# A change to a kernel

A Trainium2 kernel in Tile. Each change is traced through the code before it is run; then its result is given, and at the end why.

## The inputs

From the reference program:

~~~python
D_MODEL = 1024
BATCH = 1
SEQ = 1024
DEPTH = 2
N_MIXERS = 2
N_ATTN_LAYERS = (DEPTH + 1) // 2
N_SGU_LAYERS = DEPTH // 2
N_HEADS = 16
N_KV_HEADS = 4
HEAD_DIM = 64
Q_PER_KV = N_HEADS // N_KV_HEADS
WINDOW = 128
BLOCK = 128
Q_DIM = N_HEADS * HEAD_DIM
KV_DIM = N_KV_HEADS * HEAD_DIM
QKV_DIM = Q_DIM + 2 * KV_DIM
ALIBI_MAX_BIAS = 8.0
CHUNK = 128
SGU_HALF = 3 * D_MODEL
N_SGU_GROUPS = 8
SGU_GROUP_DIM = SGU_HALF // N_SGU_GROUPS
D_FF = 2816
CONV_WIDTH = 3
EPS = 1e-6
kernel_name = "hybrid_swa_sgu_convffn_trunk"
_drawn_inputs = setup_inputs
def setup_inputs(seed: int = 0) -> dict:
    key = jax.random.key(seed)
    ks = jax.random.split(key, 24)
    f32 = jnp.float32
    def nrm(k, shape, scale):
        return jax.random.normal(k, shape, f32) * scale
    nA, nB = N_ATTN_LAYERS, N_SGU_LAYERS
    return {
        "x": nrm(ks[0], (BATCH, SEQ, D_MODEL), 1.0),
        "attn_w_qkv": nrm(ks[1], (nA, D_MODEL, QKV_DIM), D_MODEL ** -0.5),
        "attn_b_qkv": nrm(ks[2], (nA, QKV_DIM), 0.02),
        "attn_sinks": nrm(ks[3], (nA, N_HEADS), 1.0),
        "attn_w_o": nrm(ks[4], (nA, Q_DIM, D_MODEL), Q_DIM ** -0.5),
        "attn_b_o": nrm(ks[5], (nA, D_MODEL), 0.02),
        "sgu_w_in": nrm(ks[6], (nB, D_MODEL, 2 * SGU_HALF), D_MODEL ** -0.5),
        "sgu_ln_g": 1.0 + nrm(ks[7], (nB, SGU_HALF), 0.05),
        "sgu_ln_b": nrm(ks[8], (nB, SGU_HALF), 0.02),
        "sgu_w_s": nrm(ks[9], (nB, N_SGU_GROUPS, CHUNK, CHUNK), CHUNK ** -0.5),
        "sgu_b_s": 1.0 + nrm(ks[10], (nB, N_SGU_GROUPS, CHUNK), 0.05),
        "sgu_w_out": nrm(ks[11], (nB, SGU_HALF, D_MODEL), SGU_HALF ** -0.5),
        "ffn_w_in": nrm(ks[12], (DEPTH, D_MODEL, 2 * D_FF), D_MODEL ** -0.5),
        "ffn_conv_w": nrm(ks[13], (DEPTH, CONV_WIDTH, D_FF), CONV_WIDTH ** -0.5),
        "ffn_conv_b": nrm(ks[14], (DEPTH, D_FF), 0.02),
        "ffn_w_out": nrm(ks[15], (DEPTH, D_FF, D_MODEL), D_FF ** -0.5),
        "norm_mix_pre": 1.0 + nrm(ks[16], (DEPTH, D_MODEL), 0.05),
        "norm_mix_post": 1.0 + nrm(ks[17], (DEPTH, D_MODEL), 0.05),
        "norm_ffn_pre": 1.0 + nrm(ks[18], (DEPTH, D_MODEL), 0.05),
        "norm_ffn_post": 1.0 + nrm(ks[19], (DEPTH, D_MODEL), 0.05),
    }
def setup_inputs(seed=0):
    import zlib
    import numpy as np
    out = dict(_drawn_inputs(seed))
    spreads = {}
    factors = {'sgu_ln_g': 3.713, 'sgu_ln_b': 21.816, 'ffn_conv_b': 3.548, 'sgu_b_s': 4.823}
    for name, (base, spread) in spreads.items():
        noise = np.random.default_rng([zlib.crc32(name.encode()), seed]).standard_normal(out[name].shape)
        drawn = base * np.exp(spread * noise) if base else spread * noise
        out[name] = __import__('jax').numpy.asarray(drawn.astype(out[name].dtype))
    for name, factor in factors.items():
        out[name] = (out[name] * factor).astype(out[name].dtype)
    return out
~~~

## The kernel

This version passes the check below. Parts that the changes do not touch are left out, as marked.

~~~python
from collections import deque
from contextlib import ExitStack
import concourse.bass as bass
import concourse.tile as tile
from concourse import mybir
from concourse.masks import make_identity
from concourse._compat import with_exitstack
F32 = mybir.dt.float32
F32R = mybir.dt.float32r
AF = mybir.ActivationFunctionType
ALU = mybir.AluOpType
P = 128
D = 1024
S = 1024
KC = D // P
NT = S // P
HALF = 512
NHEAD = 16
QD = 1024
KVD = 256
HD = 64
SGH = 3072
NG = 8
DFF = 2816
EPS = 1e-6
NEG = -1.0e30
PLAIN_FFN = 1
PLAIN_V = 1
@with_exitstack
def trunk_kernel(
    ctx: ExitStack,
    tc: tile.TileContext,
    x, w_qkv, b_qkv, sinks, w_o, b_o,
    sw_in, ln_g, ln_b, w_s, b_s, sw_out,
    fw_in, conv_w, conv_b, fw_out,
    n_mix_pre, n_mix_post, n_ffn_pre, n_ffn_post,
    out,
):
    nc = tc.nc
    x = x[0]
    out = out[0]
    const = ctx.enter_context(tc.tile_pool(name="const", bufs=1))
    hp = ctx.enter_context(tc.tile_pool(name="hp", bufs=1))
    accp = ctx.enter_context(tc.tile_pool(name="accp", bufs=NT))
    rawp = ctx.enter_context(tc.tile_pool(name="rawp", bufs=2))
    wp = ctx.enter_context(tc.tile_pool(name="wp", bufs=8))
    tap = ctx.enter_context(tc.tile_pool(name="tap", bufs=8))
    work = ctx.enter_context(tc.tile_pool(name="work", bufs=3))
    xnp = ctx.enter_context(tc.tile_pool(name="xnp", bufs=4))
    gainp = ctx.enter_context(tc.tile_pool(name="gainp", bufs=1))
    tiny = ctx.enter_context(tc.tile_pool(name="tiny", bufs=4))
    dram = ctx.enter_context(tc.tile_pool(name="dram", bufs=1, space=bass.MemoryType.DRAM))
    psum = ctx.enter_context(tc.tile_pool(name="psum", bufs=4, space=bass.MemoryType.PSUM))
    pso = ctx.enter_context(tc.tile_pool(name="pso", bufs=2, space=bass.MemoryType.PSUM))
    pst = ctx.enter_context(tc.tile_pool(name="pst", bufs=2, space=bass.MemoryType.PSUM))
    def mm_bank():
        return psum.tile([P, HALF], F32, name="mm", tag="mm")
    def out_bank():
        return pso.tile([P, HALF], F32, name="ob", tag="ob")
    def tr_bank():
        return pst.tile([P, HALF], F32, name="tb", tag="tb")
    ident = const.tile([P, P], F32, name="ident")
    make_identity(nc, ident)
    mhalf = const.tile([P, NT], F32, name="mhalf")
    nc.gpsimd.memset(mhalf, -0.5)
    def columns(name, rows):
        stage = work.tile([P, D], F32, name="stage", tag="work")
        n = 0
        for r in rows:
            dst = stage[n:n + r.shape[0], :P]
            if len(r.shape) == 3:
                dst = dst.rearrange("r (i d) -> r i d", i=r.shape[1])
            nc.sync.dma_start(out=dst, in_=r)
            n += r.shape[0]
        t = mm_bank()
        nc.tensor.transpose(out=t[:, :n], in_=stage[:n, :P], identity=ident[:n, :n])
        sb = const.tile([P, n], F32, name=name)
        nc.scalar.copy(out=sb, in_=t[:, :n])
        return sb
    cws, lncols = [], []
    def bcast(name, row, n, pool):
        t = pool.tile([P, n], F32, name=name, tag=name)
        nc.sync.dma_start(out=t, in_=row.partition_broadcast(P))
        return t
    def unit(src_aps, shape):
        raw = rawp.tile(shape, F32, name="raw", tag="raw")
        for sl, src in src_aps:
            nc.sync.dma_start(out=raw[sl], in_=src)
        hi = wp.tile(shape, F32R, name="whi", tag="w")
        lo = wp.tile(shape, F32R, name="wlo", tag="w")
        nc.scalar.copy(out=hi, in_=raw)
        nc.vector.tensor_tensor(out=lo, in0=raw, in1=hi.bitcast(F32), op=ALU.subtract)
        return hi, lo
    ALLS = (slice(None),)
    def in_unit(w, col):
        return unit([(ALLS, w[:, col:col + P].rearrange("(c p) n -> p c n", p=P))], [P, KC, P])
    def out_unit(src_aps):
        return unit(src_aps, [P, D])
    def passes(hi, lo, mhi, mlo):
        return ((hi, mhi), (hi, mlo), (lo, mhi))
    def in_proj(wu, h, half, parts=1):
        ps = mm_bank()
        m = HALF // parts
        for i in range(parts):
            cs = slice(i * m, (i + 1) * m)
            n = 0
            for k in range(KC):
                for a, b in passes(*wu, *h[half]):
                    nc.tensor.matmul(ps[:, cs], a[:, k, :], b[:, k, cs], start=n == 0, stop=n == 3 * KC - 1)
                    n += 1
        return ps
    def half_of(i):
        return slice(i * HALF, (i + 1) * HALF)
    def tok(t):
        return slice(t * P, (t + 1) * P)
    def rstd_of(ss, scale, n=1):
        r = tiny.tile([P, n], F32, name="rstd", tag="rstd")
        nc.gpsimd.tensor_scalar(out=r, in0=ss, scalar1=scale, scalar2=EPS, op0=ALU.mult, op1=ALU.add)
        nc.gpsimd.tensor_tensor(out=r, in0=r, in1=mhalf[:, :n], op=ALU.pow)
        return r
    def rms(src, junk):
        ss = tiny.tile([P, 1], F32, name="ss", tag="ss")
        if len(junk.shape) == 3:
            src = src.rearrange("p (k q) -> p k q", q=P)
        nc.scalar.activation(junk, src, AF.Square, accum_out=ss)
        return rstd_of(ss, 1.0 / D)
    def new_half(i):
        return (hp.tile([P, KC, HALF], F32R, name=f"hhi{i}", tag=f"hhi{i}"),
                hp.tile([P, KC, HALF], F32R, name=f"hlo{i}", tag=f"hlo{i}"))
    deferred = deque()
    def poke(keep=0):
        if len(deferred) > keep:
            deferred.popleft()()
    def flush(keep=0):
        while len(deferred) > keep:
            poke(keep)
    def new_xn():
        flush(3)
        return xnp.tile([P, D], F32, name="xn", tag="xn")
    def h_slots(h, t):
        if len(h) == t // 4:
            h.append(new_half(t // 4))
        return [a[:, :, tok(t % 4)] for a in h[t // 4]]
    def pre_norm(xt, xn, g, h, t):
        hhi, hlo = h_slots(h, t)
        r = rms(xt, hlo)
        nc.vector.scalar_tensor_tensor(out=xn, in0=xt, scalar=r, in1=g, op0=ALU.mult, op1=ALU.mult)
        def transposes():
            for q in range(2):
                tp = tr_bank().rearrange("p (k q) -> p k q", q=P)
                ks = slice(4 * q, 4 * q + 4)
                for k in range(4):
                    nc.tensor.transpose(out=tp[:, k, :], in_=xn[:, tok(4 * q + k)], identity=ident)
                nc.scalar.copy(out=hhi[:, ks], in_=tp)
                nc.vector.tensor_tensor(out=hlo[:, ks], in0=tp, in1=hhi.bitcast(F32)[:, ks], op=ALU.subtract)
        deferred.append(transposes)
    class Sub:
        def __init__(self, x_src, x_dst, g_post, g_pre, bias=None):
            self.x_src, self.x_dst = x_src, x_dst
            self.acc = [None] * NT
            self.bias = bias
            self.gpost = bcast("gpost", g_post, D, gainp)
            self.gpre = None if g_pre is None else bcast("gpre", g_pre, D, gainp)
            self.h = []
            self.ss = {}
        def xtile(self, t):
            if self.gpre is not None:
                xt = work.tile([P, D], F32, name="xt", tag="work")
            else:
                if t % 4 == 0:
                    self.xh = [hp.tile([P, 2, D], F32, name="xh", tag=tag) for tag in
                               (("hhi0", "hlo0") if t == 0 else ("hhi1", "hlo1"))]
                xt = self.xh[t // 2 % 2][:, t % 2, :]
            nc.sync.dma_start(out=xt, in_=self.x_src[tok(t), :])
            return xt
        def part(self, chunks, t, nh, ps, begun=False, last=True, y=None, junk=None):
            acc = self.acc[t][:, half_of(nh)]
            n, end = 0, 3 * len(chunks) - 1
            for ahi, alo, whi, wlo in chunks:
                for a, b in passes(ahi, alo, whi, wlo):
                    nc.tensor.matmul(ps, a, b[:, half_of(nh)], start=n == 0 and not begun, stop=n == end,
                                     skip_group_check=begun)
                    n += 1
            nc.vector.tensor_tensor(out=acc, in0=ps, in1=acc, op=ALU.add)
            if last:
                if t not in self.ss:
                    self.ss[t] = tiny.tile([P, 2], F32, name="ss2", tag="ss2")
                src = acc
                if len(junk.shape) == 3:
                    src = acc.rearrange("p (k q) -> p k q", q=P)
                nc.scalar.activation(junk, src, AF.Square, accum_out=self.ss[t][:, nh:nh + 1])
                nc.vector.tensor_tensor(out=y[:, half_of(nh)], in0=acc, in1=self.gpost[:, half_of(nh)], op=ALU.mult)
        def finish(self, t, y, xn=None):
            ss, xt = self.ss[t], self.xtile(t)
            ms = tiny.tile([P, 2], F32, name="ms", tag="ms")
            nc.vector.tensor_scalar(out=ms[:, 0:1], in0=ss[:, 0:1], scalar1=1.0 / D, scalar2=EPS,
                                    op0=ALU.mult, op1=ALU.add)
            nc.vector.scalar_tensor_tensor(out=ms[:, 1:2], in0=ss[:, 1:2], scalar=1.0 / D, in1=ms[:, 0:1],
                                           op0=ALU.mult, op1=ALU.add)
            r = tiny.tile([P, 1], F32, name="rstd", tag="rstd")
            nc.gpsimd.tensor_tensor(out=r, in0=ms[:, 1:2], in1=mhalf[:, :1], op=ALU.pow)
            final = self.gpre is None
            for cs in ([half_of(0), half_of(1)] if final else [slice(0, D)]):
                nc.vector.scalar_tensor_tensor(out=xt[:, cs], in0=y[:, cs], scalar=r, in1=xt[:, cs],
                                               op0=ALU.mult, op1=ALU.add)
                nc.sync.dma_start(out=self.x_dst[tok(t), cs], in_=xt[:, cs])
            if not final:
                pre_norm(xt, xn or new_xn(), self.gpre, self.h, t)
        def add(self, chunks, t, last):
            if self.acc[t] is None:
                self.acc[t] = accp.tile([P, D], F32, name="acc", tag="acc")
                nc.sync.dma_start(out=self.acc[t], in_=self.bias.partition_broadcast(P))
            y = new_xn() if last else None
            for nh in range(2):
                junk = h_slots(self.h, t)[0][:, 4 * nh:4 * nh + 4] if last else None
                self.part(chunks, t, nh, out_bank(), False, last, y, junk)
            if last:
                self.finish(t, y, y)
    def attention(x_src, x_dst, g_in, g_post, g_pre):
        with tc.tile_pool(name="attn", bufs=1) as ap, tc.tile_pool(name="attn2", bufs=2) as ap2, \
                tc.tile_pool(name="aact", bufs=4) as aact:
            h = []
            xts = []
            def load_x(t):
                xt = accp.tile([P, D], F32, name="x0", tag="acc")
                nc.sync.dma_start(out=xt, in_=x_src[tok(t), :])
                xts.append(xt)
            def v_weights(kk):
                return unit([(ALLS, w_qkv[0, half_of(kk), QD + KVD:].rearrange("(c p) n -> p c n", p=P))],
                            [P, 4, KVD])
            load_x(0)
            wv = [v_weights(0)]
            gin = bcast("gpre", g_in, D, gainp)
            pre_norm(xts[0], new_xn(), gin, h, 0)
            wv.append(v_weights(1))
            load_x(1)
            pre_norm(xts[1], new_xn(), gin, h, 1)
            vb = ap.tile([P, KVD], F32, name="vb")
            nc.sync.dma_start(out=vb, in_=b_qkv[0, QD + KVD:].partition_broadcast(P))
            qrow = b_qkv[0, 0:QD].rearrange("(p i r d) -> p r i d", p=2, i=2, r=4)
            cols = columns("att_cols", [b_qkv[0, QD:QD + KVD].rearrange("(c d) -> c d", d=P)] +
                           [qrow[p] for p in range(2)])
            kb = ap.tile([P, 2], F32, name="kb")
            nc.vector.tensor_scalar(out=kb, in0=cols[:, 0:2], scalar1=HD ** -0.5, scalar2=None, op0=ALU.mult)
            sk = bcast("sk", sinks[0], NHEAD, ap)
            dist = ap.tile([P, 2 * P], F32, name="dist")
            nc.gpsimd.iota(dist, pattern=[[-1, 2 * P]], base=P, channel_multiplier=1,
                           allow_small_or_imprecise_dtypes=True)
            nc.gpsimd.affine_select(out=dist, in_=dist, compare_op=ALU.is_ge, fill=-NEG, base=P,
                                    pattern=[[-1, 2 * P]], channel_multiplier=1)
            nc.gpsimd.affine_select(out=dist, in_=dist, compare_op=ALU.is_ge, fill=-NEG, base=-1,
                                    pattern=[[1, 2 * P]], channel_multiplier=-1)
            vt2 = [tap.tile([P, 4, KVD], F32, name="vt", tag="ta") for _ in range(2)]
            vt = [vt2[t // 4][:, t % 4, :] for t in range(NT)]
            def v_proj(t):
                ps = mm_bank()
                hhi, hlo = h[t // 4]
                sl = tok(t % 4)
                n = 0
                for k in range(KC):
                    for a, b in passes(hhi, hlo, *wv[k // 4]):
                        nc.tensor.matmul(ps[:, :KVD], a[:, k, sl], b[:, k % 4, :], start=n == 0, stop=n == 23)
                        n += 1
                nc.vector.tensor_tensor(out=vt[t], in0=ps[:, :KVD], in1=vb, op=ALU.add)
            keys = [[tap.tile([P, S], F32R, name="keys", tag="ta") for _ in range(2)] for _ in range(2)]
            ku, qu = {}, {}
            qs = [tap.tile([P, 2, HALF], F32R, name="qt", tag="ta") for _ in range(2)]
            def side(i):
                return slice(i * HD, (i + 1) * HD)
            def heads(c):
                return 8 * (c // 4) + c % 4, 8 * (c // 4) + 4 + c % 4
            def k_proj(p, half):
                if half == 0:
                    ku[p] = in_unit(w_qkv[0], QD + p * P)
                ps = in_proj(ku[p], h, half)
                kt = ap.tile([P, HALF], F32, name="kt")
                nc.scalar.activation(kt, ps, AF.Identity, bias=kb[:, p:p + 1], scale=HD ** -0.5)
                cs = half_of(half)
                for i in range(2):
                    own, other = side(i), side(1 - i)
                    khi, klo = keys[i]
                    nc.scalar.copy(out=khi[own, cs], in_=kt[own])
                    nc.vector.tensor_tensor(out=klo[own, cs], in0=kt[own], in1=khi.bitcast(F32)[own, cs],
                                            op=ALU.subtract)
                    for z in keys[i]:
                        z = z.bitcast(F32)
                        nc.sync.dma_start(out=z[other, cs], in_=z[own, cs])
            def q_proj(c, half):
                if half == 0:
                    qu[c] = unit([((slice(None), slice(None), slice(i * HD, (i + 1) * HD)),
                                   w_qkv[0, :, hd * HD:(hd + 1) * HD].rearrange("(c p) n -> p c n", p=P))
                                  for i, hd in enumerate(heads(c))], [P, KC, P])
                ps = in_proj(qu[c], h, half)
                lo = ap2.tile([P, HALF], F32R, name="qlo")
                for i in range(2):
                    own, other = side(i), side(1 - i)
                    q = qs[half][:, i, :]
                    nc.scalar.activation(q[own], ps[own], AF.Identity, bias=cols[own, 2 + c:3 + c])
                    nc.vector.scalar_tensor_tensor(out=lo[own], in0=ps[own], scalar=cols[own, 2 + c:3 + c],
                                                   in1=q.bitcast(F32)[own], op0=ALU.add, op1=ALU.subtract)
                    nc.sync.dma_start(out=q.bitcast(F32)[other], in_=lo.bitcast(F32)[own])
            def keys0(b, n):
                return P if 2 * b + n == 0 else 0
            bias, kept = {}, {}
            def scores(c, b):
                p, r = c // 4, c % 4
                if b == 0:
                    bias[c] = ap2.tile([P, 2, 2 * P], F32, name="bias")
                    for i in range(2):
                        nc.vector.tensor_scalar(out=bias[c][:, i, :], in0=dist,
                                                scalar1=-(2.0 ** (-8.0 * (heads(c)[i] + 1) / NHEAD)),
                                                scalar2=None, op0=ALU.mult)
                sp = [tr_bank().rearrange("p (i k) -> p i k", i=2) for _ in range(2)]
                for n in range(2):
                    t = 2 * b + n
                    seen = slice(max(t - 1, 0) * P, (max(t - 1, 0) + 2) * P)
                    for i in range(2):
                        for m, k in enumerate(keys[i]):
                            nc.tensor.matmul(sp[n][:, i, :], qs[b // 2][:, i, tok(t % 4)], k[:, seen],
                                             start=m == 0, stop=m == 1)
                pr = xnp.tile([P, D], F32, name="pr", tag="xn").rearrange("p (i n k) -> p i n k", i=2, n=2)
                mx = tiny.tile([P, 2, 2], F32, name="mx", tag="mx")
                for i in range(2):
                    for n in range(2):
                        k0 = keys0(b, n)
                        nc.vector.tensor_tensor_reduce(
                            out=pr[:, i, n, k0:], in0=sp[n][:, i, :2 * P - k0], in1=bias[c][:, i, k0:],
                            op0=ALU.add, op1=ALU.max, scale=1.0, scalar=NEG, accum_out=mx[:, i, n:n + 1])
                skb = sk[:, 8 * p + r:8 * p + r + 5:4].unsqueeze(2).broadcast_to([P, 2, 2])
                nm = tiny.tile([P, 2, 2], F32, name="nm", tag="nm")
                nc.vector.tensor_tensor(out=mx, in0=mx, in1=skb, op=ALU.max)
                nc.vector.tensor_scalar(out=nm, in0=mx, scalar1=-1.0, scalar2=None, op0=ALU.mult)
                es = tiny.tile([P, 2, 2], F32, name="es", tag="es")
                nc.vector.tensor_tensor(out=es, in0=skb, in1=mx, op=ALU.subtract)
                den = tiny.tile([P, 2, 2], F32, name="den", tag="den")
                nc.scalar.activation(es, es, AF.Exp)
                for i in range(2):
                    for n in range(2):
                        k0 = keys0(b, n)
                        nc.scalar.activation(pr[:, i, n, k0:], pr[:, i, n, k0:], AF.Exp,
                                             bias=nm[:, i, n:n + 1], accum_out=den[:, i, n:n + 1])
                nc.vector.tensor_tensor(out=den, in0=den, in1=es, op=ALU.add)
                nc.vector.reciprocal(out=den, in_=den)
                for i in range(2):
                    for n in range(2):
                        k0 = keys0(b, n)
                        nc.vector.tensor_scalar(out=pr[:, i, n, k0:], in0=pr[:, i, n, k0:],
                                                scalar1=den[:, i, n:n + 1], scalar2=None, op0=ALU.mult)
                return pr
            def values(c, b, pr):
                p = c // 4
                pt = work.tile([P, D], F32, name="pt", tag="work").rearrange("p (n k i q) -> p n k i q", n=2, k=2, i=2)
                for n in range(2):
                    k0 = keys0(b, n) // P
                    tp = mm_bank().rearrange("p (k i q) -> p k i q", k=2, i=2)
                    for kb in range(k0, 2):
                        for i in range(2):
                            nc.tensor.transpose(out=tp[:, kb, i, :], in_=pr[:, i, n, tok(kb)], identity=ident)
                    nc.scalar.copy(out=pt[:, n, k0:], in_=tp[:, k0:])
                po = mm_bank()[:, :2 * P].rearrange("p (n q) -> p n q", n=2)
                steps = [(kb, n, m) for kb, n, m in ((0, 0, 1), (1, 0, 2), (2, 1, 1)) if 2 * b - 1 + kb >= 0]
                for m, (kb, n, w) in enumerate(steps):
                    for i in range(2):
                        own = side(i)
                        probs = pt.rearrange("p n k i q -> p (n k) i q")[:, n + kb:n + kb + w, i, :]
                        vals = vt[2 * b - 1 + kb][:, p * P + i * HD:p * P + (i + 1) * HD]
                        nc.tensor.matmul(po[own, n:n + w], vals, probs, start=m == 0, stop=m == len(steps) - 1,
                                         skip_group_check=True)
                if c % 2 == 0:
                    if b == 0:
                        kept[c] = [wp.tile([P, NT, P], F32R, name="akept", tag="w") for _ in range(2)]
                    ahi, alo = (a[:, 2 * b:2 * b + 2, :] for a in kept[c])
                else:
                    ahi = aact.tile([P, 2, P], F32R, name="ahi", tag="act")
                    alo = aact.tile([P, 2, P], F32R, name="alo", tag="act")
                nc.scalar.copy(out=ahi, in_=po)
                nc.vector.tensor_tensor(out=alo, in0=po, in1=ahi.bitcast(F32), op=ALU.subtract)
                return ahi, alo
            for t in range(2, NT):
                load_x(t)
            def token_tile(t):
                if t + 2 < NT:
                    pre_norm(xts[t + 2], new_xn(), gin, h, t + 2)
                poke()
                v_proj(t)
                if t % 4 == 3:
                    k_proj(0, t // 4)
                    q_proj(0, t // 4)
            first_tiles = (range(NT - 1), (NT - 1,))
            for t in first_tiles[0]:
                token_tile(t)
            cws.extend(columns(f"cw{i}", [conv_w[i].rearrange("k (c d) -> (k c) d", d=P),
                                          conv_b[i].rearrange("(c d) -> c d", d=P)]) for i in range(2))
            lncols.append(columns("lncol", [v[0].rearrange("(c d) -> c d", d=P) for v in (ln_g, ln_b)]))
            sub = Sub(x_src, x_dst, g_post, g_pre, bias=b_o[0])
            items = [(c, b) for c in range(8) for b in range(NT // 2)]
            probs, acts, wo = {}, {}, {}
            LAG = 1
            for i in range(len(items) + LAG + 1):
                if i < len(items):
                    c, b = items[i]
                    if 0 < i < len(first_tiles):
                        for t in first_tiles[i]:
                            token_tile(t)
                    probs[i] = scores(c, b)
                    if c == 3 and b >= 2:
                        k_proj(1, b - 2)
                    if c < 7 and b % 2 == 1:
                        q_proj(c + 1, b // 2)
                j = i - LAG
                if 0 <= j < len(items):
                    acts[j] = values(*items[j], probs.pop(j))
                j -= 1
                if 0 <= j < len(items):
                    c, b = items[j]
                    if b == 0:
                        wo[c] = out_unit([((slice(n * HD, (n + 1) * HD),), w_o[0, hd * HD:(hd + 1) * HD, :])
                                          for n, hd in enumerate(heads(c))])
                    ahi, alo = acts.pop(j)
                    if c % 2 == 0:
                        continue
                    for n in range(2):
                        t = 2 * b + n
                        parts = [(ahi[:, n, :], alo[:, n, :], *wo[c])]
                        if c - 1 in kept:
                            parts.insert(0, tuple(a[:, t, :] for a in kept[c - 1]) + wo[c - 1])
                        sub.add(parts, t, c == 7)
            return sub.h
    H4 = KC // 2
    def sub_(out, a, b, eng=None):
        (eng or nc.vector).tensor_tensor(out=out, in0=a, in1=b, op=ALU.subtract)
    def add_(out, a, b, eng=None):
        (eng or nc.vector).tensor_tensor(out=out, in0=a, in1=b, op=ALU.add)
    class Blocks:
        def __init__(self, h):
            self.h = h
            self.t = {}
        def steps(self):
            (h0, l0), (h1, l1) = self.h
            def f(t):
                return t.bitcast(F32)
            for name, pool, tag in (("T2", tap, "ta"), ("T1", tap, "ta"), ("T3", accp, "acc"), ("T4", accp, "acc")):
                self.t[name] = [[pool.tile([P, 2, HALF], F32R, name=name, tag=tag) for _ in range(2)]
                                for _ in range(2)]
            def split(name, q, t):
                hi, lo = (x[q] for x in self.t[name])
                nc.scalar.copy(out=hi, in_=t)
                sub_(lo, t, f(hi))
            def temp():
                return work.tile([P, 2, HALF], F32, name="tsum", tag="work")
# ... lines 451 to 479 left out
        def __getitem__(self, name):
            if name in self.t:
                hi, lo = self.t[name]
                return lambda k: (hi[k // 2][:, k % 2, :], lo[k // 2][:, k % 2, :])
            half, k0 = {"B11": (0, 0), "B21": (0, H4), "B12": (1, 0), "B22": (1, H4)}[name]
            hi, lo = self.h[half]
            return lambda k: (hi[:, k0 + k, :], lo[:, k0 + k, :])
    TERMS = (("A11", "B11"), ("S2", "T2"), ("A12", "B21"), ("S1", "T1"), ("S3", "T3"), ("S4", "B22"), ("A22", "T4"))
# ... lines 488 to 508 left out
    def pair_unit(w, c0, c1, first=False):
        raws = []
        for col in (c0, c1):
            raw = rawp.tile([P, KC, P], F32, name="raw", tag="raw")
            nc.sync.dma_start(out=raw, in_=w[:, col:col + P].rearrange("(c p) n -> p c n", p=P))
            raws.append(raw)
        sa = xnp.tile([P, 2, H4, P], F32, name="sums", tag="xn")
        sb = xnp.tile([P, 2, H4, P], F32, name="sums", tag="xn")
        def split(src):
            t = wp.tile([P, 2, H4, P], F32R, name="wsum", tag="w")
            nc.scalar.copy(out=t[:, 0], in_=src)
            sub_(t[:, 1], src, t.bitcast(F32)[:, 0])
            return t
# ... lines 522 to 546 left out
    def pair_product(wsum, name, blocks):
        def go(bank, first):
            n = 0
            for k in range(H4):
                for x, y in passes(wsum[:, 0, k, :], wsum[:, 1, k, :], *blocks[name](k)):
                    nc.tensor.matmul(bank, x, y, start=first and n == 0, stop=n == 3 * H4 - 1,
                                     skip_group_check=True)
                    n += 1
        return go
    def pair_chain(ws, blocks, out):
        pu = gainp.tile([P, 2, HALF], F32, name="pu", tag="gpost")
        u2 = gainp.tile([P, 2, HALF], F32, name="u2", tag="gpre")[:, 0]
        a, b, c = out_bank(), mm_bank(), mm_bank()
        yield from chain([pair_product(w, t[1], blocks) for w, t in zip(ws, TERMS)], pu[:, 0], u2, pu[:, 1], a, b, c,
                         out)
    def first_chain(ws, blocks, out, p1):
# ... lines 563 to 570 left out
        u4 = gainp.tile([P, 2, HALF], F32, name="pu", tag="gpost")[:, 0]
        u2 = gainp.tile([P, 2, HALF], F32, name="u2", tag="gpre")[:, 0]
# ... lines 573 to 585 left out
    NPAIR = 6
    AHEAD = 2, 3
    class Group:
        def __init__(self, n, temps, src):
            self.n = n
            self.src = src
            self.A, self.B = [{} for _ in range(n)], [{} for _ in range(n)]
            self.temps = [pool.tile([P, 2, HALF], F32, name="sums", tag=tag) for pool, tag in temps]
        def split(self, src):
            t = wp.tile([P, 2, HALF], F32R, name="osum", tag="w")
            nc.scalar.copy(out=t[:, 0], in_=src)
            sub_(t[:, 1], src, t.bitcast(F32)[:, 0])
            return t
        def operands(self, name, g):
            s1, t2 = (self.temps[g][:, i] for i in range(2))
            x, y = {"P1": ((0, 0), (0, 0)), "P2": ((0, 1), (1, 0)), "P6": ((0, 0), t2), "P5": (s1, (0, 0)),
                    "P7": ((1, 0), (0, 1)), "P3": ((0, 1), (1, 1)), "P4": ((1, 1), (1, 0))}[name]
            return self.A[g][x] if type(x) is tuple else x, self.B[g][y] if type(y) is tuple else y
        def plus(self, dst, src):
            nc.gpsimd.dma_start(out=dst, in_=src, accum_op=ALU.add)
        def sums1(self, g):
            self.plus(self.B[g][0, 0], self.src(g, 0, 1))
            nc.sync.dma_start(out=self.temps[g][:, 1], in_=self.src(g, 1, 1))
        def sums2(self, g):
            A, B, t = self.A[g], self.B[g], self.temps[g]
            self.plus(t[:, 1], B[0, 0])
            sub_(t[:, 0], A[1, 0], A[1, 1])
            sub_(A[1, 0], A[0, 0], A[1, 0])
            sub_(A[0, 0], t[:, 0], A[0, 0])
        def sums3(self, g):
            self.plus(self.B[g][0, 1], self.src(g, 1, 1))
        def sums4(self, g):
            A, B, t = self.A[g], self.B[g], self.temps[g]
            add_(A[0, 1], A[0, 1], A[0, 0])
            self.plus(B[1, 0], t[:, 1])
    class Product:
        def __init__(self, group, name, bank, what=None, done=None, more=None, first=True):
            self.group, self.name, self.bank, self.what, self.done = group, name, bank, what, done
            self.more, self.first = more, first
        def steps(self):
            n = self.group.n
            for g in range(n):
                parts = []
                def prepare(g=g, parts=parts):
                    parts.extend([self.group.split(x) for x in self.group.operands(self.name, g)])
                def go(g=g, parts=parts):
# ... lines 632 to 637 left out
                    for t in range(4):
                        for m, (u, v) in enumerate(passes(ca[:, 0, tok(t)], ca[:, 1, tok(t)], cb[:, 0], cb[:, 1])):
                            nc.tensor.matmul(self.banks[t], u, v, start=self.first and g == 0 and m == 0,
                                             stop=last and self.more is None and m == 2, skip_group_check=True)
                        if last and self.more is not None:
                            self.more(t, self.banks[t])
                    poke()
                    if last and self.done is not None:
                        self.done(self.banks)
                yield prepare, go
    def run_products(products):
        steps = [s for p in products for s in p.steps()]
        n = 0
        def go(i0, i1):
            nonlocal n
            for i in range(i0, i1):
                while n < min(i + AHEAD[i >= 7 * NPAIR - 4] + 1, len(steps)):
                    steps[n][0]()
                    n += 1
                steps[i][1]()
# ... lines 658 to 660 left out
    def out_phase(nchunk, ad, w_out, make_sub):
        with tc.tile_pool(name="junkp", bufs=2) as junkp:
            return out_phase_(nchunk, ad, w_out, make_sub, junkp)
    def out_phase_(nchunk, ad, w_out, make_sub, junkp):
        sub = make_sub()
        n2 = nchunk // 2 - NPAIR - 1
        late, soon = ([tap.tile([P, D], F32, name="raw0", tag="ta") for _ in range(4)] for _ in range(2))
        hs = [[t[:, i] for i in range(4)] for t in
              (hp.tile([P, 4, D], F32, name="raw1", tag=tag) for tag in ("hhi0", "hlo0", "hhi1", "hlo1"))]
        def halves(tiles):
            return [t[:, half_of(i)] for t in tiles for i in range(2)]
        def w_block(j0):
            return lambda g, k, i: w_out[tok(j0 + 2 * g + k), half_of(i)]
        g1 = Group(NPAIR, [(xnp, "xn")] * 4 + [(work, "work")] * 2, w_block(0))
        slots = hs[0] + hs[1] + soon, late + hs[2] + hs[3]
        for k in range(2):
            for g in range(NPAIR):
                a, w = slots[k][2 * g:2 * g + 2]
                nc.sync.dma_start(out=a, in_=ad[2 * g + k])
                nc.sync.dma_start(out=w, in_=w_out[tok(2 * g + k), :])
                for i in range(2):
                    g1.A[g][i, k] = a[:, half_of(i)]
                    g1.B[g][k, i] = w[:, half_of(i)]
        for t in range(NT):
            sub.acc[t] = accp.tile([P, D], F32, name="acc", tag="acc")
        c = {(i, j): [sub.acc[4 * i + t][:, half_of(j)] for t in range(4)] for i in range(2) for j in range(2)}
        def four0():
            return [mm_bank() for _ in range(4)]
        def four1():
            return [out_bank() for _ in range(2)] + [tr_bank() for _ in range(2)]
        def copy_to(dst):
            def f(b):
                for t in range(4):
                    nc.scalar.copy(out=dst[t], in_=b[t])
            return f
        def add_to(dst):
            def f(b):
                for t in range(4):
                    add_(dst[t], b[t], dst[t])
            return f
        def less(dst, src):
            def f(b):
                for t in range(4):
                    sub_(dst[t], b[t], src[t])
            return f
        def from_(dst, src):
            def f(b):
                for t in range(4):
                    sub_(dst[t], src[t], b[t])
            return f
        def both(*fs):
            def f(b):
                for x in fs:
                    x(b)
            return f
        def same(p):
            return lambda: p.banks
# ... lines 718 to 730 left out
        def load(parts):
            for item in list(todo):
# ... lines 733 to 742 left out
                else:
                    nc.sync.dma_start(out=t, in_=w_out[tok(j), half_of(i)])
                    g2.B[g][k, i] = t
        units = [[], []]
        def chunk(g):
            if g >= 4:
                return
            j = nchunk - 2 + g // 2
            raw = rawp.tile([P, D], F32, name="raw", tag="raw")
            nc.sync.dma_start(out=raw, in_=w_out[tok(j), :] if g % 2 else ad[j])
            pool, tag = ((tap, "ta"), (wp, "w"))[g % 2]
            hi, lo = (pool.tile([P, D], F32R, name="ohl", tag=tag) for _ in range(2))
            nc.scalar.copy(out=hi, in_=raw)
            sub_(lo, raw, hi.bitcast(F32))
            units[g // 2] += [hi, lo]
        def part(t, nh, bank, begun=True):
            sub.part([(ahi[:, tok(t)], alo[:, tok(t)], whi, wlo) for ahi, alo, whi, wlo in units], t, nh, bank, begun,
                     True, sub.acc[t], junkp.tile([P, HALF], F32, name="junk"))
        def finish(t):
            sub.finish(t, sub.acc[t])
            poke(1)
        ww = []
        def u1(b):
            for _ in range(2):
                w = work.tile([P, 2, HALF], F32, name="u", tag="work")
                ww.extend(w[:, i] for i in range(2))
            copy_to(ww)(b)
        def u2(b):
            for t in range(4):
                add_(ww[t], b[t], ww[t])
                add_(c[1, 0][t], ww[t], c[1, 0][t])
        def u4(b):
            for t in range(4):
                sub_(ww[t], b[t], ww[t])
                add_(c[0, 1][t], ww[t], c[0, 1][t])
                add_(c[1, 1][t], ww[t], c[1, 1][t])
        def c11(t, b):
            part(t, 0, b)
        def c12(t, b):
            part(t, 1, b)
            finish(t)
        def c22(b):
            from_(c[1, 1], c[1, 1])(b)
            for t in range(4, NT):
                part(t, 1, out_bank() if t % 2 else tr_bank(), False)
        def c21(t, b):
            part(4 + t, 0, b)
            finish(4 + t)
# ... lines 791 to 799 left out
    def run(gen, *background):
        for _ in gen:
            poke()
            for b in background:
                next(b, None)
    def ffn(layer, h, make_sub):
        nfc = DFF // P
        ad = dram.tile([nfc, P, S], F32, name=f"ad{layer}")
        cw = cws[layer]
        gu, uu, gs = {}, {}, {}
        def tap_w(k, j):
            return cw[:, k * nfc + j:k * nfc + j + 1]
        def new_gs(j):
            gs[j] = gsp.tile([P, 2 + S], F32, name="gs")
            nc.gpsimd.memset(gs[j][:, 0:2], 0.0)
        def conv(j, cv, t0, n):
            nc.scalar.activation(cv, gs[j][:, 2 + t0:2 + t0 + n], AF.Copy, scale=tap_w(2, j))
            for k in (1, 0):
                nc.vector.scalar_tensor_tensor(out=cv, in0=gs[j][:, k + t0:k + t0 + n], scalar=tap_w(k, j),
                                               in1=cv, op0=ALU.mult, op1=ALU.add)
            nc.scalar.activation(cv, cv, AF.Gelu_apprx_tanh, bias=tap_w(3, j))
        with tc.tile_pool(name="gsp", bufs=2) as gsp, tc.tile_pool(name="cvp", bufs=4) as cvp:
            def part(j, half, parts):
# ... lines 823 to 829 left out
                cv = cvp.tile([P, HALF], F32, name="cv", tag="cv")
# ... lines 831 to 835 left out
            for j in range(2):
                run(part(j, 0, 2))
            flush()
            blocks = Blocks(h)
            bs = blocks.steps()
# ... lines 841 to 846 left out
            def gate(j, first=False):
                cv = {}
                def cv_of(i, jj):
                    return cv[i, jj] if first and i == 0 else cv[i][:, half_of(jj)]
                def g_out(i, jj, ps, rest):
                    dst = gs[j + i][:, 2 + jj * HALF:2 + (jj + 1) * HALF]
                    if rest is None:
                        nc.scalar.copy(out=dst, in_=ps)
                    else:
                        add_(dst, ps, rest)
                    if first and i == 0:
                        cv[i, jj] = cvp.tile([P, HALF], F32, name="cv", tag="cv")
                        conv(j, cv[i, jj], jj * HALF, HALF)
                    elif i != jj:
                        cv[i] = work.tile([P, S], F32, name="cv", tag="work")
                        conv(j + i, cv[i], 0, S)
                def u_out(i, jj, ps, rest):
                    dst = cv_of(i, jj)
                    if rest is not None:
                        add_(rest, ps, rest)
                        ps = rest
                    nc.vector.tensor_tensor(out=dst, in0=ps, in1=dst, op=ALU.mult)
                    if first and i == 0:
                        nc.sync.dma_start(out=ad[j][:, half_of(jj)], in_=dst)
                    elif i != jj:
                        nc.sync.dma_start(out=ad[j + i], in_=cv[i])
# ... lines 873 to 878 left out
            gc = first_chain(gw, blocks, g_out, cvp.tile([P, HALF], F32, name="p1", tag="cv"))
# ... lines 880 to 882 left out
            uc = first_chain(uw, blocks, u_out, cvp.tile([P, HALF], F32, name="p1", tag="cv"))
# ... lines 884 to 897 left out
    def sgu(h, make_sub):
        nb = SGH // HALF
        nj = SGH // P
        vd = dram.tile([S, SGH], F32, name="vd")
        ad = dram.tile([nj, P, S], F32, name="ads")
        mv = const.tile([P, NT, 2], F32, name="mv")
        rv = const.tile([P, NT], F32, name="rv")
        NQ = HALF // 2
        with tc.tile_pool(name="vsp", bufs=2) as vsp, tc.tile_pool(name="vst", bufs=1) as vst:
            st = vst.tile([P, NT, 2 * nb, 6], F32, name="st")
            for n in range(PLAIN_V):
                wu = []
                for k2 in range(KC // 2):
                    wu.append(unit([(ALLS, sw_in[0, 2 * k2 * P:(2 * k2 + 2) * P, SGH + n * HALF:SGH + (n + 1) * HALF]
                                     .rearrange("(c p) n -> p c n", p=P))], [P, 2, HALF]))
                    if n:
                        if k2 == 0:
                            banks = [mm_bank() for _ in range(4)] + [out_bank() for _ in range(2)] + \
                                [tr_bank() for _ in range(2)]
                        v_part(h, wu[-1], banks, k2, range(NT))
                        for _ in range(6):
                            next(bs, None)
                if n == 0:
                    banks = [mm_bank() for _ in range(4)]
                    for t in range(4):
                        for k2 in range(KC // 2):
                            v_part(h, wu[k2], banks, k2, [t])
                        poke()
                    flush()
                    banks += [out_bank() for _ in range(2)] + [tr_bank() for _ in range(2)]
                    for k2 in range(KC // 2):
                        v_part(h, wu[k2], banks, k2, range(4, NT))
                    blocks = Blocks(h)
                    bs = blocks.steps()
                for t in range(NT):
                    vs = vsp.tile([P, HALF], F32, name="vs")
                    nc.scalar.activation(vs, banks[t], AF.Gelu_apprx_tanh)
                    for i in range(2):
                        nc.vector.bn_stats(out=st[:, t, 2 * n + i, :], in_=vs[:, i * NQ:(i + 1) * NQ])
                    nc.sync.dma_start(out=vd[tok(t), half_of(n)], in_=vs)
            run(bs)
            def raw_block(n, i, k, pool, tag):
                t = pool.tile([P, H4, NQ], F32, name="rawv", tag=tag)
                c = SGH + n * HALF + i * NQ
                nc.sync.dma_start(out=t, in_=sw_in[0, half_of(k), c:c + NQ].rearrange("(c p) n -> p c n", p=P))
                return t
            def split(src):
                hi = wp.tile([P, H4, NQ], F32R, name="vhi", tag="w")
                lo = wp.tile([P, H4, NQ], F32R, name="vlo", tag="w")
                nc.scalar.copy(out=hi, in_=src)
                sub_(lo, src, hi.bitcast(F32))
                return hi, lo
            for n in range(PLAIN_V, nb):
# ... lines 951 to 955 left out
                if first:
                    sums = [xnp.tile([P, H4, NQ], F32, name="sums", tag="xn") for _ in range(2)] + [a21, a12]
                else:
                    sums = [work.tile([P, H4, NQ], F32, name="sums", tag="work") for _ in range(4)]
                ws = weight_sums(a11, a12, a21, a22, *sums, split, first)
                def product(w, name):
                    def go(bank, first):
                        for r in range(2):
                            for q in range(2):
                                m = 0
                                for k in range(H4):
                                    bh, bl = (x[:, tok(2 * r + q)] for x in blocks[name](k))
                                    for x, y in passes(bh, bl, w[0][:, k, :], w[1][:, k, :]):
                                        nc.tensor.matmul(bank[r][:, q * NQ:(q + 1) * NQ], x, y,
                                                         start=first and q == 0 and m == 0, stop=m == 3 * H4 - 1,
                                                         skip_group_check=True)
                                        m += 1
                    return go
                def v_out(r, i, jj, ps, rest, to=None):
                    if rest is None:
                        rest = vsp.tile([P, HALF], F32, name="vs")
# ... lines 977 to 992 left out
                p1 = vsp.tile([P, 2, HALF], F32, name="p1")
                u2 = gainp.tile([P, 2, HALF], F32, name="u2", tag="gpost")
                u4 = gainp.tile([P, 2, HALF], F32, name="u4", tag="gpre")
                go = [product(w, t[1]) for w, t in zip(ws, TERMS)]
                def each(f):
                    for r in range(2):
                        f(r)
                go[0](a, True)
                each(lambda r: nc.scalar.copy(out=p1[:, r], in_=a[r]))
                if first:
                    d = [tr_bank() for _ in range(2)]
                    go[2](a, False)
                    each(lambda r: v_out(r, 0, 0, a[r], None))
# ... lines 1006 to 1021 left out
                each(lambda r: v_out(r, 1, 0, c[r], u2[:, r]))
            for t in range(NT):
                nc.vector.bn_aggr(out=mv[:, t, :], in_=st[:, t, :, :])
            nc.gpsimd.tensor_scalar(out=rv, in0=mv[:, :, 1], scalar1=EPS, scalar2=None, op0=ALU.add)
            nc.gpsimd.tensor_tensor(out=rv, in0=rv, in1=mhalf, op=ALU.pow)
        with tc.tile_pool(name="sgu", bufs=1) as sp, tc.tile_pool(name="wsp", bufs=2) as wsp, \
                tc.tile_pool(name="vnp", bufs=3) as vnp, tc.tile_pool(name="sgp", bufs=3) as sgp:
            lncol = lncols[0]
            ones = sp.tile([P, P], F32, name="ones")
            nc.gpsimd.memset(ones, 1.0)
            def group_weights(g):
                bs = wsp.tile([P, P], F32, name="bs")
                nc.sync.dma_start(out=bs, in_=b_s[0, g].partition_broadcast(P))
                ws = wsp.tile([P, P], F32, name="ws")
                nc.sync.dma_start(out=ws, in_=w_s[0, g])
                nc.gpsimd.affine_select(out=ws, in_=ws, compare_op=ALU.is_ge, fill=0.0, base=0,
                                        pattern=[[-1, P]], channel_multiplier=1)
                tp = tr_bank()
                nc.tensor.transpose(out=tp[:, :P], in_=ws, identity=ident)
                wst = wsp.tile([P, P], F32, name="wst")
                nc.scalar.copy(out=wst, in_=tp[:, :P])
                tp = tr_bank()
                nc.tensor.matmul(tp[:, :P], ones, wst, start=True, stop=True)
                rs = wsp.tile([P, P], F32, name="rs")
                nc.scalar.copy(out=rs, in_=tp[:, :P])
                return wst, rs, bs
            gws, tb = {}, {}
            def need(j):
                for g in range(j // 3, (min(j + 1, nj - 1)) // 3 + 1):
                    if g not in gws:
                        gws[g] = group_weights(g)
            def needs(j):
                yield
                need(j)
                yield
            need(0)
            for j in range(0, nj, 2):
                ws = pair_unit(sw_in[0], j * P, (j + 1) * P)
                ut = {}
                for i in range(2):
                    wst, rs, bs = gws[(j + i) // 3]
                    tb[i] = sgp.tile([P, P], F32, name="tb")
                    nc.vector.scalar_tensor_tensor(out=tb[i], in0=rs, scalar=lncol[:, nj + j + i:nj + j + i + 1],
                                                   in1=bs, op0=ALU.mult, op1=ALU.add)
                def v_norm(i, jj):
                    vn = vnp.tile([P, 4, P], F32, name="vn")
                    nc.sync.dma_start(out=vn, in_=vd[half_of(jj), tok(j + i)].rearrange("(t p) d -> p t d", p=P))
                    for t in range(4):
                        tt = 4 * jj + t
                        nc.gpsimd.tensor_scalar(out=vn[:, t, :], in0=vn[:, t, :], scalar1=mv[:, tt, 0:1],
                                                scalar2=rv[:, tt:tt + 1], op0=ALU.subtract, op1=ALU.mult)
                    return vn
                def u_out(i, jj, ps, rest):
                    if i not in ut:
                        ut[i] = work.tile([P, S], F32, name="ut", tag="work")
# ... lines 1077 to 1081 left out
                    vn = v_norm(i, jj)
                    sv = tr_bank().rearrange("p (t q) -> p t q", t=4)
                    for t in range(4):
                        nc.tensor.matmul(sv[:, t, :], vn[:, t, :], gws[(j + i) // 3][0], start=True, stop=True)
                    nc.vector.scalar_tensor_tensor(out=vn, in0=sv, scalar=lncol[:, j + i:j + i + 1],
                                                   in1=tb[i].unsqueeze(1).broadcast_to([P, 4, P]),
                                                   op0=ALU.mult, op1=ALU.add)
                    nc.vector.tensor_tensor(out=dst, in0=dst, in1=vn.rearrange("p t q -> p (t q)"), op=ALU.mult)
# ... lines 1090 to 1093 left out
    def v_part(h, wu, banks, k2, tiles):
        for t in tiles:
            hhi, hlo = h[t // 4]
            for kk in range(2):
                k = 2 * k2 + kk
                for m, (a, b) in enumerate(passes(hhi, hlo, *wu)):
                    nc.tensor.matmul(banks[t], a[:, k, tok(t % 4)], b[:, kk, :], start=k == 0 and m == 0,
                                     stop=k == KC - 1 and m == 2)
    xs = [dram.tile([S, D], F32, name=f"xs{i}") for i in range(3)]
# ... lines 1103 to 1106 left out
_INS = ["x", "attn_w_qkv", "attn_b_qkv", "attn_sinks", "attn_w_o", "attn_b_o",
# ... lines 1108 to 1110 left out
_OUT = (1, S, D)
def kernel(**inputs):
# ... lines 1113 to 1117 left out
    for name in _INS:
        a = _np.ascontiguousarray(inputs[name])
        arrays[f"in_{name}"] = a
        args.append(nc.dram_tensor(f"in_{name}", a.shape, mybir.dt.from_np(a.dtype), kind="ExternalInput").ap())
    args.append(nc.dram_tensor("out_x", _OUT, F32, kind="ExternalOutput").ap())
# ... lines 1123 to 1127 left out
~~~

## The check

Each version is built for the chip and then run in the instruction-level simulator with its race detector on. The run must end, and the outputs must be finite and agree with the reference within bounds. A version can fail by a data race, a semaphore race, a deadlock, NaN or inf, wrong values, a read of memory that it has not written, or a refusal by the build. The simulator fills memory that was never written with NaN and refuses most reads of bytes that still belong to an earlier tile. Tile gives a tile its slot at its first write; tiles of one tag take their slots in the order in which the code first writes them, while other ready work may be reordered; a deadlock over slots is found when the kernel is built.

## Change 1, to the kernel above

~~~diff
--- before.py
+++ after.py
@@ -26,6 +26,7 @@
 NEG = -1.0e30
 PLAIN_FFN = 1
 PLAIN_V = 1
+START = 32
 @with_exitstack
 def trunk_kernel(
     ctx: ExitStack,
@@ -229,9 +230,13 @@
                 return unit([(ALLS, w_qkv[0, half_of(kk), QD + KVD:].rearrange("(c p) n -> p c n", p=P))],
                             [P, 4, KVD])
             load_x(0)
+            gin = bcast("gpre", g_in, D, gainp)
             wv = [v_weights(0)]
-            gin = bcast("gpre", g_in, D, gainp)
+            tb = tr_bank()
+            for i in range(START):
+                nc.tensor.transpose(out=tb[:, tok(i % 4)], in_=ident, identity=ident)
             pre_norm(xts[0], new_xn(), gin, h, 0)
+            flush()
             wv.append(v_weights(1))
             load_x(1)
             pre_norm(xts[1], new_xn(), gin, h, 1)
@@ -381,7 +386,7 @@
             def token_tile(t):
                 if t + 2 < NT:
                     pre_norm(xts[t + 2], new_xn(), gin, h, t + 2)
-                poke()
+                flush(min(2, NT - 1 - t))
                 v_proj(t)
                 if t % 4 == 3:
                     k_proj(0, t // 4)
~~~

### Trace

**Step 1. Inventory.**
- Hunk 1: a module constant `START = 32`.
- Hunk 2a: the `bcast("gpre", ...)` load moves ahead of `v_weights(0)`. It touches gainp tag "gpre", the sync queue, rawp "raw" and wp "w".
- Hunk 2b: a tile `tb = tr_bank()` (pst, tag "tb", 2 slots) takes 32 transposes of `ident`.
- Hunk 2c: `flush()` after the first `pre_norm` touches `deferred`, pst, and h half 0, token tile 0.
- Hunk 3: in `token_tile`, `poke()` becomes `flush(min(2, NT - 1 - t))`.

**Step 2. The moved load.** `gin` is written by `t = pool.tile(...)` and one DMA, and is first read in `pre_norm(xts[0], new_xn(), gin, h, 0)`. Does anything between use tag "gpre" or need weights first? `v_weights(0)` uses only "raw" and "w". The order of first writes inside each of those tags stays wv0 hi, lo, then wv1 hi, lo. Only the DMA issue order changes, and Tile supplies the waits.

**Step 3. The added transposes.** `ident` is filled by `make_identity(nc, ident)` at the top of the kernel, so every byte exists before the read, and Tile orders PE behind that writer. `tok(i % 4)` gives columns 0:128 for i=0, 384:512 for i=3, 256:384 for i=18 and 384:512 for i=31. The tile is 512 fp32 columns, 2 KiB, exactly one bank. Input, identity and output are all F32; the same form appears as `nc.tensor.transpose(out=tp[:, :P], in_=ws, identity=ident)`. The operands sit in SBUF and the result in PSUM, as TensorE requires.

Each column block is written 8 times. Does a repeat matter? Nothing reads `tb`, so its content cannot reach an output. Could its bits harm the next tenant? The slot goes on to `pre_norm`'s transposes, which overwrite whole blocks, and later to groups whose first matmul sets `start`. The Trainium skill says a first-flag matmul clears the bits of its bank and overwrites, so no residue is added.

**Step 4. Slots of "tb".** Printed first-write order: the new tile, then two banks for token tile 0 (q=0, q=1). The q=1 bank reuses the new tile's slot. Its release waits only on accessors, all of them PE transposes of `ident`, and those depend on nothing later. A cycle would need one of these to wait on a later instruction; the only input is `ident`. PE writes followed by PE writes stay in program order, which the Trainium skill states for matmuls; a transpose is a matmul in transpose mode. Names: the local `tb` and `i` in `attention` are captured by no nested function; `sgu` defines its own `tb`.

**Step 5. The early flush.** After `pre_norm` for tile 0, `deferred` is [0]; `flush()` uses keep=0 and empties it. The closure reads xn0, written by `scalar_tensor_tensor`, and writes hhi, then hlo over the Square junk. The RMS write to hlo is traced first, so Tile orders the overwrite. Then tile 1 leaves `deferred` = [1].

**Step 6. Loop by hand.** Is tile t always transposed before `v_proj(t)`?
- t=0: append 2, [1,2], keep 2, nothing runs. Tile 0 ran in step 5, so `v_proj(0)` reads written data.
- t=1: [1,2,3], keep 2, runs 1.
- t=2: runs 2.
- t=3: appends 5, runs 3; `k_proj(0, 0)` and `q_proj(0, 0)` need 0..3, all issued.
- t=4: appends 6, runs 4.
- t=5: appends 7, [5,6,7], keep min(2,2)=2, runs 5.
- t=6: nothing appended, [6,7], keep 1, runs 6.
- t=7 (at i=1): [7], keep 0, runs 7, then `k_proj(0, 1)` covers 4..7.

An unwritten h slice is never reached.

**Step 7. xn slots.** There are four slots. xn4 is allocated at t=2 and takes xn0's slot, long transposed. xn7 at t=5 takes xn3's slot; tile 3 ran at t=3. `scores(0, 0)` runs with [7] pending and takes `pr` in xn4's slot, whose transposes were issued at t=4. The second `pr`, at i=1, follows `token_tile(7)`. No allocation precedes the reads that free its slot, and `flush(3)` in `new_xn` never meets more than two entries here.

**Step 8. Queue state afterwards.** `deferred` is empty after t=7, so the closures added by `finish` start from a clean queue. SBUF use is unchanged; the pst pool keeps its two banks.

**Step 9. Weighing.** The left-out parts lie outside this region. The riskiest access is `v_proj(0)`, which no longer has a transpose issued in its own trip; the new `flush()` closes it. A builder check against a PSUM tile never read remains an unknown, with no printed line pointing to one. The forecast is a pass.

Verdict before the run: it passes the check (chance of passing: 93 in 100).

### Result

The version passed the check. It also gave the right result on a Trainium2 chip.

## Why change 1 passed

A near version read memory that it had not written, or went out of bounds:

~~~text
RuntimeError: Attempt to read data for sbuf tensor hhi1_333 (id: 52) accessed memory that's uninitialized
~~~

From that version to this one:

~~~diff
--- before.py
+++ after.py
@@ -387,5 +387,5 @@
                 if t + 2 < NT:
                     pre_norm(xts[t + 2], new_xn(), gin, h, t + 2)
-                flush(1)
+                flush(min(2, NT - 1 - t))
                 v_proj(t)
                 if t % 4 == 3:
~~~

The place most easily broken is the tail of the token loop. `flush(keep)` stops once `len(deferred)` equals `keep`, and `token_tile` appends a new `pre_norm` only while `t + 2 < NT`. At t=6 and t=7 nothing is appended, so a fixed `keep` above 0 would strand the last transposes.

`flush(min(2, NT - 1 - t))` closes this. Its `keep` is 2 through t=5, then 1, then 0. With [1] queued after the early `flush()`, trip t runs tile t for t=1..7, and tile 0 ran earlier. Every `v_proj(t)` therefore reads written slices of `hhi` and `hlo`, and `k_proj(0, 1)` sees tiles 4 to 7.

The near version had `flush(1)`. It ran tile 1 at t=0, and so on up to tile 6 at t=5. At t=6 and t=7 the queue was [7], whose length does not exceed 1, so tile 7's closure had not run when `v_proj(7)` read `hhi1`. The message names `hhi1`, uninitialized. The reader is likely `v_proj(7)`, since the message does not name it. `hlo1` had at least the `Square` junk of `rms` written there.

The deciding rule comes from the code: the closure must be issued before the read. In the earlier kernel `poke()`, whose `keep` is 0, drained one entry on every trip.

The trace in hindsight. The forecast was right. Step 6 decided it: recounting the queue gives the same tiles, with `keep` 1 at t=6 and 0 at t=7, while the near version keeps 1 on every trip and so strands tile 7 at t=7. Step 7's slot order also recounts correctly: the fifth xn tile takes the first one's slot, and the first `pr` takes the slot of the fifth. The result settles step 9's doubt about a PSUM tile that is written and never read: build and check accept it here. No step rested on a left-out line.

To carry over. When a change replaces one pop per trip by a drain down to a kept count, run the last trips, where nothing more is appended, and check that the kept count falls to zero before the last consumer reads.
